# Rescheduling the gating-branch GELU and layer-norm statistics inside the triangular-inverse levels

A Trainium2 kernel in raw Bass, reviewed for correctness before it was run.

## The reference

~~~python
import math
import jax, jax.numpy as jnp
from jax import lax
import numpy as np
D_MODEL = 1024
BATCH = 1
SEQ = 512
DEPTH = 1
CHUNK = 64
D_MIX = D_MODEL
GM_GROUPS = 8
GM_GROUP_DIM = 64
GM_WIDTH = GM_GROUPS * GM_GROUP_DIM
GM_BLOCK = 128
DN_HEADS = 4
DN_HEAD_DIM = 128
DN_WIDTH = DN_HEADS * DN_HEAD_DIM
DN_CONV = 4
D_IN = 2 * GM_WIDTH + 4 * DN_WIDTH + 2 * DN_HEADS
D_FF = 2816
EPS = 1e-6
def rmsnorm(x, g):
    xf = x.astype(jnp.float32)
    y = xf * lax.rsqrt(jnp.mean(xf * xf, axis=-1, keepdims=True) + EPS)
    return (y * g.astype(jnp.float32)).astype(x.dtype)
def layernorm(x, g, b):
    xf = x.astype(jnp.float32)
    mu = jnp.mean(xf, axis=-1, keepdims=True)
    var = jnp.mean(jnp.square(xf - mu), axis=-1, keepdims=True)
    y = (xf - mu) * lax.rsqrt(var + EPS)
    return (y * g.astype(jnp.float32) + b.astype(jnp.float32)).astype(x.dtype)
def l2norm(x):
    return x * lax.rsqrt(jnp.sum(x * x, axis=-1, keepdims=True) + EPS)
def swiglu(x, w_gate, w_up, w_down):
    return (jax.nn.silu(x @ w_gate) * (x @ w_up)) @ w_down
def chunk_causal_mask(n):
    c = jnp.arange(n) // CHUNK
    return c[None, :] <= c[:, None]
def spatial_gating(u, v, w_s, b_s, ln_g, ln_b):
    B, T, _ = v.shape
    v = layernorm(v, ln_g, ln_b)
    nb = T // GM_BLOCK
    vb = v.reshape(B, nb, GM_BLOCK, GM_GROUPS, GM_GROUP_DIM)
    w = jnp.where(chunk_causal_mask(GM_BLOCK)[None], w_s, 0.0).astype(v.dtype)
    mixed = jnp.einsum('gij,bnjgc->bnigc', w, vb) + b_s.T[:, :, None].astype(v.dtype)
    return u * mixed.reshape(B, T, GM_WIDTH)
def causal_dwconv(x, w):
    K, C = w.shape
    return lax.conv_general_dilated(
        x, w[:, None, :].astype(x.dtype), window_strides=(1,), padding=[(K - 1, 0)],
        dimension_numbers=('NWC', 'WIO', 'NWC'), feature_group_count=C)
def gated_delta_rule(q, k, v, beta, g):
    B, T, H, Dk = q.shape
    Dv = v.shape[-1]
    C = CHUNK
    N = T // C
    scale = Dk ** -0.5
    def to_chunks(t):
        return t.reshape(B, N, C, H, *t.shape[3:]).swapaxes(2, 3)
    q, k, v = to_chunks(q * scale), to_chunks(k), to_chunks(v)
    beta, g = to_chunks(beta), to_chunks(g)
    g = jnp.cumsum(g, axis=-1)
    tri = jnp.tril(jnp.ones((C, C), bool))
    strict = jnp.tril(jnp.ones((C, C), bool), -1)
    decay = jnp.exp(jnp.where(tri, g[..., :, None] - g[..., None, :], -jnp.inf))
    k_beta = k * beta[..., None]
    v_beta = v * beta[..., None]
    L = jnp.where(strict, jnp.einsum('bnhid,bnhjd->bnhij', k_beta, k) * decay, 0.0)
    eye = jnp.eye(C, dtype=L.dtype)
    rhs = jnp.concatenate([v_beta, k_beta * jnp.exp(g)[..., None]], axis=-1)
    sol = lax.linalg.triangular_solve(L + eye, rhs, left_side=True, lower=True,
                                      unit_diagonal=True)
    u_c, w_c = sol[..., :Dv], sol[..., Dv:]
    attn = jnp.where(tri, jnp.einsum('bnhid,bnhjd->bnhij', q, k) * decay, 0.0)
    g_last = g[..., -1]
    k_dec = k * jnp.exp(g_last[..., None] - g)[..., None]
    q_dec = q * jnp.exp(g)[..., None]
    xs = tuple(jnp.moveaxis(t, 1, 0) for t in (q_dec, k_dec, u_c, w_c, attn, g_last))
    def step(S, inp):
        qd, kd, uc, wc, a, gl = inp
        v_new = uc - jnp.einsum('bhcd,bhde->bhce', wc, S)
        o = jnp.einsum('bhcd,bhde->bhce', qd, S) + jnp.einsum('bhij,bhje->bhie', a, v_new)
        S = S * jnp.exp(gl)[..., None, None] + jnp.einsum('bhcd,bhce->bhde', kd, v_new)
        return S, o
    S0 = jnp.zeros((B, H, Dk, Dv), q.dtype)
    _, o = lax.scan(step, S0, xs)
    return jnp.moveaxis(o, 0, 1).swapaxes(2, 3).reshape(B, T, H, Dv)
def first_inputs(seed: int = 0) -> dict:
    key = jax.random.key(seed)
    ks = jax.random.split(key, 24)
    f32 = jnp.float32
    L = DEPTH
    def nrm(k, shape, scale):
        return jax.random.normal(k, shape, f32) * scale
    def gain(k, shape):
        return 1.0 + 0.05 * jax.random.normal(k, shape, f32)
    dt = jnp.exp(jax.random.uniform(ks[13], (L, DN_HEADS), f32, math.log(1e-3), math.log(1e-1)))
    return {
        "x": jax.random.normal(ks[0], (BATCH, SEQ, D_MODEL), f32),
        "ffn1_norm": gain(ks[1], (L, D_MODEL)),
        "ffn1_w_gate": nrm(ks[2], (L, D_MODEL, D_FF), D_MODEL ** -0.5),
        "ffn1_w_up": nrm(ks[3], (L, D_MODEL, D_FF), D_MODEL ** -0.5),
        "ffn1_w_down": nrm(ks[4], (L, D_FF, D_MODEL), D_FF ** -0.5),
        "mix_norm": gain(ks[5], (L, D_MODEL)),
        "w_in": nrm(ks[6], (L, D_MODEL, D_IN), D_MODEL ** -0.5),
        "gm_ln_g": gain(ks[7], (L, GM_WIDTH)),
        "gm_ln_b": nrm(ks[8], (L, GM_WIDTH), 0.02),
        "gm_w_s": nrm(ks[9], (L, GM_GROUPS, GM_BLOCK, GM_BLOCK), GM_BLOCK ** -0.5),
        "gm_b_s": 1.0 + nrm(ks[10], (L, GM_GROUPS, GM_BLOCK), 0.1),
        "dn_conv_w": nrm(ks[11], (L, DN_CONV, 3 * DN_WIDTH), DN_CONV ** -0.5),
        "dn_a_log": jnp.log(jax.random.uniform(ks[12], (L, DN_HEADS), f32, 1.0, 16.0)),
        "dn_dt_bias": dt + jnp.log(-jnp.expm1(-dt)),
        "dn_norm": gain(ks[14], (L, DN_HEAD_DIM)),
        "w_out": nrm(ks[15], (L, D_MIX, D_MODEL), D_MIX ** -0.5),
        "ffn2_norm": gain(ks[16], (L, D_MODEL)),
        "ffn2_w_gate": nrm(ks[17], (L, D_MODEL, D_FF), D_MODEL ** -0.5),
        "ffn2_w_up": nrm(ks[18], (L, D_MODEL, D_FF), D_MODEL ** -0.5),
        "ffn2_w_down": nrm(ks[19], (L, D_FF, D_MODEL), D_FF ** -0.5),
        "final_norm": gain(ks[20], (D_MODEL,)),
    }
def first_block(x, ffn1_norm, ffn1_w_gate, ffn1_w_up, ffn1_w_down, mix_norm, w_in,
              gm_ln_g, gm_ln_b, gm_w_s, gm_b_s, dn_conv_w, dn_a_log, dn_dt_bias, dn_norm,
              w_out, ffn2_norm, ffn2_w_gate, ffn2_w_up, ffn2_w_down, final_norm):
    B, T, _ = x.shape
    split_at = [GM_WIDTH, 2 * GM_WIDTH, 2 * GM_WIDTH + 3 * DN_WIDTH,
                2 * GM_WIDTH + 4 * DN_WIDTH, 2 * GM_WIDTH + 4 * DN_WIDTH + DN_HEADS]
    for l in range(DEPTH):
        x = x + 0.5 * swiglu(rmsnorm(x, ffn1_norm[l]), ffn1_w_gate[l], ffn1_w_up[l], ffn1_w_down[l])
        h = rmsnorm(x, mix_norm[l])
        p = h @ w_in[l]
        u_a, v_a, qkv, z, b_raw, a_raw = jnp.split(p, split_at, axis=-1)
        y_a = spatial_gating(jax.nn.gelu(u_a), jax.nn.gelu(v_a), gm_w_s[l], gm_b_s[l],
                             gm_ln_g[l], gm_ln_b[l])
        qkv = jax.nn.silu(causal_dwconv(qkv, dn_conv_w[l])).astype(jnp.float32)
        q, k, v = jnp.split(qkv, 3, axis=-1)
        q = l2norm(q.reshape(B, T, DN_HEADS, DN_HEAD_DIM))
        k = l2norm(k.reshape(B, T, DN_HEADS, DN_HEAD_DIM))
        v = v.reshape(B, T, DN_HEADS, DN_HEAD_DIM)
        beta = jax.nn.sigmoid(b_raw.astype(jnp.float32))
        g = -jnp.exp(dn_a_log[l].astype(jnp.float32)) * jax.nn.softplus(
            a_raw.astype(jnp.float32) + dn_dt_bias[l].astype(jnp.float32))
        o = gated_delta_rule(q, k, v, beta, g)
        zg = jax.nn.silu(z.astype(jnp.float32)).reshape(B, T, DN_HEADS, DN_HEAD_DIM)
        y_b = (rmsnorm(o, dn_norm[l]) * zg).reshape(B, T, DN_WIDTH).astype(x.dtype)
        x = x + jnp.concatenate([y_a, y_b], axis=-1) @ w_out[l]
        x = x + 0.5 * swiglu(rmsnorm(x, ffn2_norm[l]), ffn2_w_gate[l], ffn2_w_up[l], ffn2_w_down[l])
    return rmsnorm(x, final_norm)
N_META = 16
BLOCK = 128
PAD = BLOCK - N_META
HEAD_DIM = 64
SB_HEADS = 8
SB_WIDTH = SB_HEADS * HEAD_DIM
SWA_Q_HEADS = 16
SWA_KV_HEADS = 2
SWA_GROUP = SWA_Q_HEADS // SWA_KV_HEADS
SWA_WIDTH = SWA_Q_HEADS * HEAD_DIM
SWA_KV_WIDTH = SWA_KV_HEADS * HEAD_DIM
WINDOW = 128
ROPE_THETA = 10000.0
RMS_EPS = 1e-6
SPLITS = (SB_WIDTH, SB_WIDTH, SB_WIDTH, SWA_WIDTH, SWA_KV_WIDTH, SWA_KV_WIDTH, SB_WIDTH, SWA_WIDTH, D_MODEL, D_MODEL)
IN_COLS = sum(SPLITS)
def rms_norm(x, g):
    xf = x.astype(jnp.float32)
    y = xf * lax.rsqrt(jnp.mean(xf * xf, axis=-1, keepdims=True) + RMS_EPS)
    return (y * g.astype(jnp.float32)).astype(x.dtype)
def rope(x, pos):
    half = HEAD_DIM // 2
    inv = ROPE_THETA ** (-jnp.arange(half, dtype=jnp.float32) / half)
    ang = pos.astype(jnp.float32)[:, None] * inv[None, :]
    cos = jnp.cos(ang)[None, :, None, :]
    sin = jnp.sin(ang)[None, :, None, :]
    x1 = x[..., :half].astype(jnp.float32)
    x2 = x[..., half:].astype(jnp.float32)
    out = jnp.concatenate([x1 * cos - x2 * sin, x2 * cos + x1 * sin], axis=-1)
    return out.astype(x.dtype)
def stick_breaking_attention(q, k, v, valid):
    B, L, H, d = q.shape
    scale = d ** -0.5
    outs = []
    for blk in range(L // BLOCK):
        q0 = blk * BLOCK
        end = q0 + BLOCK
        z = jnp.einsum('bqhd,bkhd->bhqk', q[:, q0:end], k[:, :end],
                       preferred_element_type=jnp.float32) * scale
        t = q0 + jnp.arange(BLOCK)
        s = jnp.arange(end)
        mask = (s[None, :] < t[:, None]) & valid[None, :end]
        log_beta = jax.nn.log_sigmoid(z)
        log_1m = jnp.where(mask, log_beta - z, 0.0)
        rev = lax.cumsum(log_1m, axis=3, reverse=True)
        suffix = jnp.concatenate([rev[..., 1:], jnp.zeros_like(rev[..., :1])], axis=-1)
        w = jnp.where(mask, jnp.exp(log_beta + suffix), 0.0)
        outs.append(jnp.einsum('bhqk,bkhd->bqhd', w.astype(v.dtype), v[:, :end]))
    return jnp.concatenate(outs, axis=1)
def sliding_window_sink_attention(q, k, v, sinks, valid):
    B, L, Hq, d = q.shape
    nb = L // BLOCK
    scale = d ** -0.5
    qb = q.reshape(B, nb, BLOCK, SWA_KV_HEADS, SWA_GROUP, d)
    def band(t):
        tb = t.reshape(B, nb, BLOCK, SWA_KV_HEADS, d)
        prev = jnp.pad(tb[:, :-1], ((0, 0), (1, 0), (0, 0), (0, 0), (0, 0)))
        return jnp.concatenate([prev, tb], axis=2)
    kb, vb = band(k), band(v)
    vblk = valid.reshape(nb, BLOCK)
    kvalid = jnp.concatenate([jnp.pad(vblk[:-1], ((1, 0), (0, 0)), constant_values=False), vblk], axis=1)
    scores = jnp.einsum('bnqhgd,bnkhd->bnhgqk', qb, kb,
                        preferred_element_type=jnp.float32) * scale
    diff = (BLOCK + jnp.arange(BLOCK))[:, None] - jnp.arange(2 * BLOCK)[None, :]
    mask = ((diff >= 0) & (diff < WINDOW))[None] & kvalid[:, None, :]
    scores = jnp.where(mask[None, :, None, None], scores, -jnp.inf)
    sink = sinks.astype(jnp.float32).reshape(SWA_KV_HEADS, SWA_GROUP)[None, None, :, :, None, None]
    sink = jnp.broadcast_to(sink, scores.shape[:-1] + (1,))
    probs = jax.nn.softmax(jnp.concatenate([scores, sink], axis=-1), axis=-1)[..., :-1]
    o = jnp.einsum('bnhgqk,bnkhd->bnqhgd', probs.astype(v.dtype), vb)
    return o.reshape(B, L, Hq * d)
def second_inputs(seed: int = 0) -> dict:
    key = jax.random.key(seed)
    ks = jax.random.split(key, 10)
    f32 = jnp.float32
    x = jax.random.normal(ks[0], (BATCH, SEQ, D_MODEL), f32)
    meta_tokens = jax.random.normal(ks[1], (N_META, D_MODEL), f32)
    norm_gain = 1.0 + 0.02 * jax.random.normal(ks[2], (DEPTH, D_MODEL), f32)
    w_in = jax.random.normal(ks[3], (DEPTH, D_MODEL, IN_COLS), f32) * D_MODEL ** -0.5
    w_branch_sb = jax.random.normal(ks[4], (DEPTH, SB_WIDTH, D_MODEL), f32) * SB_WIDTH ** -0.5
    w_branch_swa = jax.random.normal(ks[5], (DEPTH, SWA_WIDTH, D_MODEL), f32) * SWA_WIDTH ** -0.5
    w_out = jax.random.normal(ks[6], (DEPTH, D_MODEL, D_MODEL), f32) * D_MODEL ** -0.5
    attn_sinks = jax.random.normal(ks[7], (DEPTH, SWA_Q_HEADS), f32)
    final_norm_gain = 1.0 + 0.02 * jax.random.normal(ks[8], (D_MODEL,), f32)
    return {"x": x, "meta_tokens": meta_tokens, "norm_gain": norm_gain, "w_in": w_in,
            "w_branch_sb": w_branch_sb, "w_branch_swa": w_branch_swa, "w_out": w_out,
            "attn_sinks": attn_sinks, "final_norm_gain": final_norm_gain}
def second_block(x, meta_tokens, norm_gain, w_in, w_branch_sb, w_branch_swa, w_out, attn_sinks, final_norm_gain):
    B = x.shape[0]
    meta = jnp.broadcast_to(meta_tokens[None].astype(x.dtype), (B, N_META, D_MODEL))
    pad = jnp.zeros((B, PAD, D_MODEL), x.dtype)
    h = jnp.concatenate([pad, meta, x], axis=1)
    L = h.shape[1]
    idx = jnp.arange(L)
    valid = idx >= PAD
    pos = idx - PAD
    offsets = [int(o) for o in np.cumsum(SPLITS)[:-1]]
    for l in range(DEPTH):
        xn = rms_norm(h, norm_gain[l])
        proj = xn @ w_in[l]
        sb_q, sb_k, sb_v, sw_q, sw_k, sw_v, sb_z, sw_z, g_sb, g_sw = jnp.split(proj, offsets, axis=-1)
        o_sb = stick_breaking_attention(sb_q.reshape(B, L, SB_HEADS, HEAD_DIM),
                                        sb_k.reshape(B, L, SB_HEADS, HEAD_DIM),
                                        sb_v.reshape(B, L, SB_HEADS, HEAD_DIM), valid).reshape(B, L, SB_WIDTH)
        q = rope(sw_q.reshape(B, L, SWA_Q_HEADS, HEAD_DIM), pos)
        k = rope(sw_k.reshape(B, L, SWA_KV_HEADS, HEAD_DIM), pos)
        o_sw = sliding_window_sink_attention(q, k, sw_v.reshape(B, L, SWA_KV_HEADS, HEAD_DIM),
                                             attn_sinks[l], valid)
        y_sb = (o_sb * jax.nn.silu(sb_z)) @ w_branch_sb[l]
        y_sw = (o_sw * jax.nn.silu(sw_z)) @ w_branch_swa[l]
        merged = jax.nn.sigmoid(g_sb) * y_sb + jax.nn.sigmoid(g_sw) * y_sw
        h = h + merged @ w_out[l]
    return rms_norm(h, final_norm_gain)[:, BLOCK:]
def setup_inputs(seed=0):
    out = dict(first_inputs(seed))
    for name, value in second_inputs(seed + 1).items():
        if name != "x":
            out[name + "_2"] = value
    return out
def reference(
    x, ffn1_norm, ffn1_w_gate, ffn1_w_up, ffn1_w_down, mix_norm, w_in, gm_ln_g, gm_ln_b, gm_w_s,
    gm_b_s, dn_conv_w, dn_a_log, dn_dt_bias, dn_norm, w_out, ffn2_norm, ffn2_w_gate, ffn2_w_up,
    ffn2_w_down, final_norm, meta_tokens_2, norm_gain_2, w_in_2, w_branch_sb_2, w_branch_swa_2,
    w_out_2, attn_sinks_2, final_norm_gain_2,
):
    x = first_block(
        x, ffn1_norm, ffn1_w_gate, ffn1_w_up, ffn1_w_down, mix_norm, w_in, gm_ln_g, gm_ln_b,
        gm_w_s, gm_b_s, dn_conv_w, dn_a_log, dn_dt_bias, dn_norm, w_out, ffn2_norm, ffn2_w_gate,
        ffn2_w_up, ffn2_w_down, final_norm,
    )
    return second_block(
        x, meta_tokens_2, norm_gain_2, w_in_2, w_branch_sb_2, w_branch_swa_2, w_out_2,
        attn_sinks_2, final_norm_gain_2,
    )
_drawn_inputs = setup_inputs
def setup_inputs(seed=0):
    import zlib
    import numpy as np
    out = dict(_drawn_inputs(seed))
    spreads = {}
    factors = {'gm_ln_g': 3.445,
     'gm_ln_b': 8.0,
     'dn_norm': 3.304,
     'ffn2_norm': 3.352,
     'norm_gain_2': 8.0,
     'attn_sinks_2': 8.0,
     'final_norm_gain_2': 2.702}
    for name, (base, spread) in spreads.items():
        noise = np.random.default_rng([zlib.crc32(name.encode()), seed]).standard_normal(out[name].shape)
        drawn = base * np.exp(spread * noise) if base else spread * noise
        out[name] = __import__('jax').numpy.asarray(drawn.astype(out[name].dtype))
    for name, factor in factors.items():
        out[name] = (out[name] * factor).astype(out[name].dtype)
    return out
~~~

## The kernel before

This version passed the check below.

Parts that the change does not touch are left out, as marked.

~~~python
from contextlib import ExitStack
import numpy as np
import concourse.bass as bass
from concourse import mybir
P = 128
F32 = mybir.dt.float32
F32R = mybir.dt.float32r
ALU = mybir.AluOpType
ACT = mybir.ActivationFunctionType
AX_X = mybir.AxisListType.X
T = 512
D = 1024
KD = D // P
TT = T // P
FF = 2816
FP = FF // (2 * P)
SLAB = 2048
SC = SLAB // KD
META = 16
TM = META + T
CH = 64
NC = T // CH
H = 4
LEVELS = 6
GG = 8
HD = 64
NEG = -1e30
V_FFN1, V_MIX, V_FFN2, V_FIN1, V_N2, V_DN, V_CONV = 0, 8, 16, 24, 32, 40, 41
ROWS = V_CONV + 48
V_FG2 = ROWS
N_FFN1 = 0
N_MIX = N_FFN1 + 3 * FP
MIX_SLABS = (4, 5, 6, 7, 8, 9, 2, 3, 0, 1, 10, 11)
# ... lines 34 to 37 left out
N_BR = N_P2 + len(P2_SLABS)
N_OUT2 = N_BR + 6
N_SLABS = N_OUT2 + 4
def constants():
# ... lines 42 to 66 left out
    ang = np.tile(inv, 4)[:, None] * np.arange(TM, dtype=np.float32)[None, :]
# ... lines 68 to 70 left out
def program(nc, a, out):
    with ExitStack() as ctx:
        sem = lambda name: ctx.enter_context(nc.semaphore(name))
# ... lines 74 to 132 left out
        Z = sb("Z", [P, H, T])
# ... lines 134 to 141 left out
        S = sb("S", [P, 2, T])
        vtok_at = cursor[0]
        vtok = sb("vtok", [P, TT, T])
        wsT_at = cursor[0]
        wsT = sb("wsT", [P, GG, P])
# ... lines 147 to 217 left out
        banks = [ctx.enter_context(nc.psum_tensor(f"bank{i}", [P, 512], F32)) for i in range(8)]
# ... lines 219 to 277 left out
        gate_w_done = sem("gate_w_done")
        gate_v_out = sem("gate_v_out")
        gate_v_gelu = sem("gate_v_gelu")
        ln_stats = sem("ln_stats")
        ln_root = sem("ln_root")
# ... lines 283 to 456 left out
        def _(pool):
# ... lines 458 to 476 left out
            n = N_MIX + 7
            assert N_SLABS % 2 and n % 2 == 0
            slabs(2, n)
            split(n, 0, n // 2 + 1)
# ... lines 481 to 494 left out
            for t in range(TT):
                nc.gpsimd.tensor_scalar(vtok[:, t], vtok[:, t], mv[:, t, 0:1], rln[:, t:t + 1], ALU.subtract, ALU.mult).then_inc(ln_applied, 1)
            for step, op in ((0, ALU.mult), (1, ALU.add)):
                for t in range(TT):
                    pool.wait_ge(ln_applied, 4 * step + t + 1)
                    nc.gpsimd.tensor_tensor(vtok[:, t], vtok[:, t], lnc[:, step], op).then_inc(ln_applied, 1)
            split(n + 3, 1, n // 2 + 2)
            slabs(n + 4, N_SLABS - 1)
            split(N_SLABS - 1, 0, N_SLABS // 2 + 1)
        @block.scalar
        def _(act):
            A = nc.scalar.activation
# ... lines 507 to 513 left out
            def root(q):
                act.preload_act_table_set("natural_log_exp_and_others")
                act.wait_ge(sums_mm, q + 1)
                A(rstd[:], banks[4][:], ACT.Ln, bias=epsc, scale=1.0 / D).then_inc(log_done, 1)
# ... lines 518 to 524 left out
            def ffn(base):
# ... lines 526 to 537 left out
                with act.Fori(1, FP) as i:
                    pair(i, True)
            act.preload_act_table_set("natural_log_exp_and_others")
            act.wait_ge(slab_loaded[0], 16)
            nc.scalar.copy(w_hi[:, 0], raw[:, 0]).then_inc(slab_high, 1)
# ... lines 543 to 551 left out
            for d in range(KD):
                high(0, d)
            for d in range(KD):
                square(0, d)
            root(0)
            act.wait_ge(meta_loaded, 16)
            A(meta_sq[:], meta_in[:], ACT.Square, accum_out=tiny[0:META, 0:1]).then_inc(meta_act, 1)
            act.wait_ge(meta_act, 1)
            A(tiny[0:META, 1:2], tiny[0:META, 0:1], ACT.Ln, bias=epsc[0:META], scale=1.0 / D).then_inc(meta_act, 1)
            act.wait_ge(meta_act, 2)
            A(tiny[0:META, 2:3], tiny[0:META, 1:2], ACT.Exp, scale=-0.5).then_inc(meta_act, 1)
            act.wait_ge(heads_loaded, 48)
            ffn(0)
            norm(1)
            act.wait_ge(mix_loaded, 80)
            nc.scalar.copy(wba_hi[:, 0:KD * 8], wba[:].rearrange("p k c -> p (k c)")).then_inc(ba_split, 1)
            act.preload_act_table(ACT.Silu)
            for j in range(12):
                if j == 8:
                    act.preload_act_table_set("natural_log_exp_and_others")
                    hp = lambda ap: ap.rearrange("p (h t) -> p h t", h=4)
                    ba = banks[5][:, 0:32].rearrange("p (t c) -> p c t", c=8)
                    act.wait_ge(ba_mm, 2)
                    A(hp(s_e), ba[:, 0:4], ACT.Exp, scale=-1.0).then_inc(decay_act, 1)
                    act.wait_ge(decay_dve, 2)
                    A(s_t, s_a, ACT.Abs).then_inc(decay_act, 1)
                    act.wait_ge(decay_act, 2)
                    A(s_t, s_t, ACT.Exp, scale=-1.0).then_inc(decay_act, 1)
                    act.wait_ge(decay_act, 3)
                    A(s_t, s_t, ACT.Ln, bias=1.0).then_inc(decay_act, 1)
                    A(s_ea[:, 0:4], hvec[:, 1], ACT.Exp).then_inc(decay_act, 1)
                    act.wait_ge(decay_dve, 7)
                    A(s_eg, s_c[:, 0], ACT.Exp).then_inc(decay_act, 1)
                    act.wait_ge(decay_dve, 9)
                    A(s_kd, s_kd, ACT.Exp).then_inc(decay_act, 1)
                    A(egl[:], s_c[:, 2:4], ACT.Exp).then_inc(decay_act, 1)
                    def l2_root(i):
                        act.wait_ge(len_mm, i + 1)
                        if i >= 2:
                            act.wait_ge(len_done, i - 1)
                        A(gs[:, i % 2], banks[4 + i % 2][:], ACT.Ln, bias=epsc).then_inc(len_root, 1)
                        act.wait_ge(len_root, 2 * i + 1)
                        A(gs[:, i % 2], gs[:, i % 2], ACT.Exp, scale=-0.5).then_inc(len_root, 1)
                    for i in range(9):
                        if i < 8:
                            act.wait_ge(qkv_done, i + 1)
                            if i >= 2:
                                act.wait_ge(len_mm, i - 1)
                            A(sq[:, i % 2], qkv[:, i], ACT.Square).then_inc(len_sq, 1)
                        if i:
                            l2_root(i - 1)
                    act.preload_act_table(ACT.Silu)
                act.wait_ge(conv_done, j + 1)
                A(qkv[:, j], hf[:, j % 2], ACT.Silu).then_inc(qkv_done, 1)
            act.preload_act_table_set("natural_log_exp_and_others")
            def gate_ev(j):
                t = j % 4
                act.wait_ge(eighths_used, 8 * (N_MIX + 6) + 4 * (j // 2) + 4)
                nc.scalar.mul(vtok[:, t, (j // 4) * SC:(j // 4 + 1) * SC], banks[(7, 0, 1, 7)[j // 2]][:, (j % 2) * SC:(j % 2 + 1) * SC],
                              rtok[:, t:t + 1]).then_inc(gate_v_out, 1)
            for h in range(H):
                act.wait_ge(g_rows_mm, h + 1)
                if h:
                    act.wait_ge(decay_arg, 2 * h)
                    act.wait_ge(g_rows_exp, h)
                else:
                    act.wait_ge(len_done, 8)
                nc.scalar.copy(gs[:, 0], banks[2][:]).then_inc(g_rows, 1)
                act.wait_ge(g_rows, h + 1)
                if h:
                    act.wait_ge(q_decayed, h)
                A(gs[:, 1], gs[:, 0], ACT.Exp).then_inc(g_rows_exp, 1)
                for part, bias in ((0, s_ngc), (1, s_c[:, 0])):
                    act.wait_ge(decay_arg, 2 * h + part + 1)
                    for p in range(4):
                        e = (sq, hf)[h % 2][:, part, p * P:(p + 1) * P]
                        A(e, e, ACT.Exp,
                          bias=bias[:, 4 * h + p:4 * h + p + 1]).then_inc(decay_exp, 1)
                for j in ((0, 1), (2, 3), (), (4, 5, 6, 7))[h]:
                    gate_ev(j)
            act.wait_ge(gate_v_out, 8)
            for t in range(TT):
                A(vtok[:, t], vtok[:, t], ACT.Gelu_apprx_tanh).then_inc(gate_v_gelu, 1)
            for g in range(2):
                if g:
                    act.wait_ge(ln_stats, 8)
                    A(rln[:], mv[:, :, 1], ACT.Ln, bias=epsc).then_inc(ln_root, 1)
                    act.wait_ge(ln_root, 1)
                    A(rln[:], rln[:], ACT.Exp, scale=-0.5).then_inc(ln_root, 1)
                for level in range(1, LEVELS):
                    for hh in range(2):
                        n = (g * (LEVELS - 1) + level - 1) * 2 + hh
                        act.wait_ge(mz_mm, n + 1)
                        if n >= 2:
                            act.wait_ge(zt_mm, n - 1)
                        nc.scalar.copy(Pp[:, hh], banks[hh][:]).then_inc(mz_out, 1)
            for h in range(H):
                act.wait_ge(w_mm, h + 1)
                nc.scalar.mul(kb[:, h], banks[6 + h % 2][:], -1.0).then_inc(neg_w_done, 1)
            for c in range(NC):
                if c >= 4:
                    act.wait_ge(ya_done, 4)
                    nc.scalar.copy(yh(c - 4), ya[:, c - 4]).then_inc(y_high, 1)
                act.wait_ge(uz_out, c + 1)
                if c < 4:
                    A(gs[:, c % 2], gs[:, c % 2], ACT.Gelu_apprx_tanh).then_inc(uz_act, 1)
                else:
                    A(zT[:, c - 4], zT[:, c - 4], ACT.Silu).then_inc(uz_act, 1)
            act.preload_act_table_set("natural_log_exp_and_others")
            for h in range(H + 2):
                if h < H:
                    act.wait_ge(o_out, h + 1)
                    if h >= 2:
                        act.wait_ge(o_sq_mm, h - 1)
                    A(sq[:, h % 2], vb[:, h], ACT.Square).then_inc(o_sq, 1)
                e = h - 1
                if 0 <= e < H:
                    act.wait_ge(o_sq_mm, e + 1)
                    if e >= 2:
                        act.wait_ge(o_normed, e - 1)
                    A(gs[:, e % 2], banks[4 + e % 2][:], ACT.Ln, bias=epsc, scale=1.0 / P).then_inc(o_root, 1)
                    act.wait_ge(o_root, 2 * e + 1)
                    A(gs[:, e % 2], gs[:, e % 2], ACT.Exp, scale=-0.5).then_inc(o_root, 1)
                e = h - 2
                if e >= 0:
                    act.wait_ge(yb_done, e + 1)
                    nc.scalar.copy(yh(4 + e), vb[:, e]).then_inc(y_high, 1)
            norm(2)
            ffn(2 * FP)
            for d in range(KD):
                high(3, d)
            for d in range(KD):
                act.wait_ge(sq_added, 24 + 2 * d)
                A(sq[:, 0], xT[:, d], ACT.Square).then_inc(sq_done, 1)
                A(sq[:, 1], xT[:, d], ACT.Square, scale=cols[:, V_FIN1 + d:V_FIN1 + d + 1]).then_inc(sq_done, 1)
            root(3)
            act.wait_ge(two_norms_dve, 2)
            A(gs[:, 1], gs[:, 1], ACT.Ln, bias=epsc, scale=1.0 / D).then_inc(two_norms_act, 1)
            act.wait_ge(two_norms_act, 1)
            A(gs[:, 1], gs[:, 1], ACT.Exp, scale=-0.5).then_inc(two_norms_act, 1)
            act.wait_ge(rtok_done, 2)
            for s in range(2):
                for t in range(TT):
                    if t % 2 == 0:
                        act.wait_ge(eighths_used, 8 * (N_P2 + 4 + s) + 2 * t + 4)
                    nc.scalar.mul(Vs[:, t, s * SC:(s + 1) * SC], banks[4 + t // 2][:, SC * (t % 2):SC * (t % 2) + SC], rtok[:, t:t + 1]).then_inc(v_out, 1)
                nc.scalar.copy(Vm[:, s * SC:(s + 1) * SC], banks[6][0:META, 0:SC]).then_inc(v_out, 1)
            act.wait_ge(vw_turned, 2)
            nc.scalar.copy(Vw[:].rearrange("p a b -> p (a b)"), banks[4][:]).then_inc(v_out, 1)
            nc.scalar.copy(Vwm[:], banks[6][0:META, 0:P]).then_inc(v_out, 1)
            act.preload_act_table_set("natural_log_exp_and_others")
            act.wait_ge(zm_mm, 1)
            A(sq[:, 0], banks[2][:], ACT.Abs).then_inc(zm_act, 1)
            act.wait_ge(zm_act, 1)
            A(sq[:, 0], sq[:, 0], ACT.Exp, scale=-1.0).then_inc(zm_act, 1)
            act.wait_ge(zm_act, 2)
            A(sq[:, 0], sq[:, 0], ACT.Ln, bias=1.0).then_inc(zm_act, 1)
            act.wait_ge(zm_dve, 1)
            for step in range(32 + 3):
                u = step
                if u < 32:
                    n = (u % 4 + 1) * P
                    act.wait_ge(z_mm, u + 1)
                    if u >= 2:
                        act.wait_ge(arg_done, u - 1)
                    A(sq[:, u % 2, 0:n], banks[u % 2][:, 0:n], ACT.Abs).then_inc(sp_act, 1)
                    act.wait_ge(sp_act, 3 * u + 1)
                    A(sq[:, u % 2, 0:n], sq[:, u % 2, 0:n], ACT.Exp, scale=-1.0).then_inc(sp_act, 1)
                    act.wait_ge(sp_act, 3 * u + 2)
                    A(sq[:, u % 2, 0:n], sq[:, u % 2, 0:n], ACT.Ln, bias=1.0).then_inc(sp_act, 1)
                u = step - 1
                if 0 <= u < 32:
                    n = (u % 4 + 1) * P
                    act.wait_ge(arg_done, u + 1)
                    A(unit_buf(u)[:, 0:n], unit_buf(u)[:, 0:n], ACT.Exp).then_inc(weights_done, 1)
                    if u % 4 == 3:
                        h = u // 4
# ... lines 729 to 744 left out
            for t in range(12):
                act.wait_ge(gates_out, t + 1)
                A(zs[:, t], zs[:, t], ACT.Silu).then_inc(zs_silu, 1)
            act.preload_act_table_set("exp_and_others")
            def tanh(m):
                act.wait_ge(gates_out, 12 + m + 1)
                A(gt(m), gt(m), ACT.Tanh, scale=0.5).then_inc(merge_tanh, 1)
            for step in range(32 + 3):
# ... lines 753 to 764 left out
                if 0 <= v < 32:
# ... lines 766 to 771 left out
                    else:
# ... lines 773 to 775 left out
                        nc.scalar.copy(w2[0:META, :, 0], b2[0:META, :, 0]).then_inc(weights2_out, 1)
                if step < 32 and (3 * step + 3) // 8 > 3 * step // 8:
                    tanh(3 * step // 8)
            act.wait_ge(pv2_mm, 32)
# ... lines 780 to 792 left out
            for half in range(2):
                for t in range(TT):
# ... lines 795 to 798 left out
                    if half:
                        if t == 0:
                            act.preload_act_table_set("natural_log_exp_and_others")
                        act.wait_ge(out_sum, t + 1)
                        A(tiny[:, 20 + t:21 + t], tiny[:, 16 + t:17 + t], ACT.Ln, bias=epsc, scale=1.0 / D).then_inc(out_root, 1)
# ... lines 804 to 806 left out
        def _(dve):
            V = nc.vector
# ... lines 809 to 928 left out
                    dve.wait_ge(ba_mm, 1)
                    V.tensor_tensor(baf[:], banks[4][0:8, :], rstd[0:8, :], ALU.mult).then_inc(decay_dve, 1)
                if j == 7:
                    hp = lambda ap: ap.rearrange("p (h t) -> p h t", h=4)
                    head4 = lambda ap: ap.unsqueeze(2).to_broadcast([P, 4, 4])
                    ba = banks[5][:, 0:32].rearrange("p (t c) -> p c t", c=8)
                    dve.wait_ge(ba_mm, 2)
                    dve.wait_ge(decay_act, 1)
                    V.tensor_tensor(hp(s_a), ba[:, 4:8], head4(hvec[:, 0]), ALU.add).then_inc(decay_dve, 1)
                    V.tensor_scalar(s_e, s_e, 1.0, None, ALU.add).then_inc(decay_dve, 1)
                    dve.wait_ge(decay_dve, 3)
                    V.reciprocal(s_beta, s_e).then_inc(decay_dve, 1)
                    dve.wait_ge(decay_act, 5)
                    V.scalar_tensor_tensor(out=s_t, in0=s_a, scalar=0.0, in1=s_t, op0=ALU.max, op1=ALU.add).then_inc(decay_dve, 1)
                    dve.wait_ge(decay_dve, 5)
                    V.scalar_tensor_tensor(out=hp(s_g), in0=hp(s_t), scalar=-1.0, in1=head4(s_ea[:, 0:4]), op0=ALU.mult, op1=ALU.mult).then_inc(decay_dve, 1)
                    dve.wait_ge(cum_mm, 1)
                    V.tensor_copy(s_c.rearrange("p a b -> p (a b)"), banks[5][:, 0:64]).then_inc(decay_dve, 1)
                    dve.wait_ge(decay_dve, 7)
                    V.tensor_scalar(s_ngc, s_c[:, 0], -1.0, None, ALU.mult).then_inc(decay_dve, 1)
                    V.tensor_tensor(s_kd, s_c[:, 1], s_c[:, 0], ALU.subtract).then_inc(decay_dve, 1)
                    dve.wait_ge(decay_act, 6)
                    V.tensor_tensor(s_be, s_beta, s_eg, ALU.mult).then_inc(decay_dve, 1)
                if j == 9:
                    for i in range(8):
                        dve.wait_ge(len_root, 2 * i + 2)
                        V.scalar_tensor_tensor(out=qkv[:, i], in0=qkv[:, i], scalar=P ** -0.5 if i < 4 else 1.0, in1=gs[:, i % 2],
                                               op0=ALU.mult, op1=ALU.mult).then_inc(len_done, 1)
            dve.wait_ge(decay_act, 8)
            dve.wait_ge(decay_dve, 10)
            for h in range(H):
                at = slice(4 * h, 4 * h + 4)
                e = (sq, hf)[h % 2]
                dve.wait_ge(k_turned, h + 1)
                V.tensor_tensor(quarters(kb[:, h]), quarters(banks[5][:]), per_block(s_be[:, at]), ALU.mult).then_inc(k_tok_done, 1)
                V.tensor_tensor(quarters(kd[:, h]), quarters(banks[5][:]), per_block(s_kd[:, at]), ALU.mult).then_inc(k_tok_done, 1)
                dve.wait_ge(v_turned, h + 1)
                V.tensor_tensor(quarters(vb[:, h]), quarters(banks[6][:]), per_block(s_beta[:, at]), ALU.mult).then_inc(v_beta, 1)
                dve.wait_ge(decay_exp, 8 * h + 4)
                dve.wait_ge(kq_mm, h + 1)
                V.tensor_tensor(atT(h), banks[4][:], e[:, 0], ALU.mult).then_inc(qk_decayed, 1)
                dve.wait_ge(g_rows_exp, h + 1)
                V.tensor_tensor(qT(h), qT(h), gs[:, 1], ALU.mult).then_inc(q_decayed, 1)
                dve.wait_ge(decay_exp, 8 * h + 8)
                for p in range(4):
                    c = slice(p * P, (p + 1) * P)
                    ins = V.scalar_tensor_tensor(out=Lm(h)[:, c], in0=banks[3][:, c], scalar=s_beta[:, 4 * h + p:4 * h + p + 1], in1=e[:, 1, c],
                                                 op0=ALU.mult, op1=ALU.mult)
                ins.then_inc(l_done, 1)
            for g in range(2):
                for hh in range(2):
                    h = 2 * g + hh
                    dve.wait_ge(l_done, h + 1)
                    if g:
                        dve.wait_ge(zt_mm, 2 * (LEVELS - 1) - 1 + hh)
                    V.tensor_tensor(quarters(Mm[:, hh]), quarters(Lm(h)), over4(mixm[:, 6]), ALU.mult).then_inc(m_done, 1)
                    dve.wait_ge(m_done, (g * LEVELS) * 2 + hh + 1)
                    V.tensor_tensor(quarters(Tm[:, hh]), over4(ident), quarters(Mm[:, hh]), ALU.subtract).then_inc(t_init, 1)
                for hh in range(2):
                    h = 2 * g + hh
                    dve.wait_ge(m_turned, h + 1)
                    V.tensor_tensor(quarters(Z[:, h]), over4(ident), quarters(banks[2 + hh][:]), ALU.subtract).then_inc(z_done, 1)
                for level in range(LEVELS):
                    for hh in range(2 if level < LEVELS - 1 else 0):
                        h = 2 * g + hh
                        if level == 0:
                            dve.wait_ge(m_turned, h + 1)
                            dve.wait_ge(t_init, h + 1)
                        else:
                            dve.wait_ge(mz_mm, (g * (LEVELS - 1) + level - 1) * 2 + hh + 1)
                        V.tensor_tensor(quarters(Mm[:, hh]), quarters(Lm(h)), over4(mixm[:, 7 + level]), ALU.mult).then_inc(m_done, 1)
                    for hh in range(2 if level else 0):
                        h = 2 * g + hh
                        n = (g * (LEVELS - 1) + level - 1) * 2 + hh
                        dve.wait_ge(zt_mm, n + 1)
                        if level == 1:
                            dve.wait_ge(z_done, g * 2 * LEVELS + hh + 1)
                        V.tensor_tensor(Z[:, h], Z[:, h], banks[2 + hh][:], ALU.subtract).then_inc(z_done, 1)
                        if level < LEVELS - 1:
                            V.tensor_tensor(Tm[:, hh], Tm[:, hh], banks[4 + hh][:], ALU.subtract).then_inc(t_done, 1)
                    if g == 0 and level in (2, 3):
                        dve.wait_ge(gate_v_gelu, TT)
                        for t in range(2 * level - 4, 2 * level - 2):
                            V.bn_stats(st6[:, t], vtok[:, t]).then_inc(ln_stats, 1)
                    if g == 0 and level == 4:
                        dve.wait_ge(ln_stats, 4)
                        for t in range(TT):
                            V.bn_aggr(mv[:, t], st6[:, t]).then_inc(ln_stats, 1)
            for m in range(4):
                dve.wait_ge(gate_mm, m + 1)
                V.tensor_tensor(quarters(ya[:, m]), quarters(banks[m][:]), over4(bs[:, m]), ALU.add).then_inc(gate_mixed, 1)
            def ya_low(m):
                dve.wait_ge(y_high, m + 1)
                V.tensor_tensor(yl(m), ya[:, m], yh(m).bitcast(F32), ALU.subtract).then_inc(y_split, 1)
            for c in range(NC):
                r = slice(CH * (c % 2), CH * (c % 2) + CH)
                dve.wait_ge(vnew_mm, c + 1)
                V.tensor_copy(vnew[r], banks[4][r]).then_inc(vnew_done, 1)
                if c < NC - 1:
                    dve.wait_ge(state_mm, c + 1)
                    if c == 0:
                        V.tensor_copy(S[:, 1], banks[5][:]).then_inc(state_done, 1)
                    else:
                        dve.wait_ge(state_done, c)
                        for h in range(H):
                            hc = slice(h * P, (h + 1) * P)
                            ins = V.scalar_tensor_tensor(out=S[:, (c + 1) % 2, hc], in0=S[:, c % 2, hc],
                                                         scalar=egl[:, c % 2, 4 * h + c // 2:4 * h + c // 2 + 1], in1=banks[5][:, hc],
                                                         op0=ALU.mult, op1=ALU.add)
                        ins.then_inc(state_done, 1)
                if 1 <= c <= 4:
                    dve.wait_ge(uz_act, c)
                    dve.wait_ge(gate_mixed, c)
                    V.tensor_tensor(ya[:, c - 1], ya[:, c - 1], gs[:, (c - 1) % 2], ALU.mult).then_inc(ya_done, 1)
                if c > 4:
                    ya_low(c - 5)
                if c == NC - 1:
                    ya_low(3)
                    dve.wait_ge(chunk_out_mm, NC)
                    for h in range(H):
                        V.tensor_copy(vb[:, h], banks[h][:]).then_inc(o_out, 1)
                dve.wait_ge(eighths_used, 8 * (N_MIX + 8) + 4 * c + 4)
                if 2 <= c < 4:
                    dve.wait_ge(ya_done, c - 1)
                V.tensor_tensor(gs[:, c % 2] if c < 4 else zT[:, c - 4], banks[6 + c % 2][:], rstd[:], ALU.mult).then_inc(uz_out, 1)
            for h in range(H + 1):
                if h < H:
                    dve.wait_ge(o_root, 2 * h + 2)
                    V.scalar_tensor_tensor(out=vb[:, h], in0=vb[:, h], scalar=cols[:, V_DN:V_DN + 1], in1=gs[:, h % 2],
                                           op0=ALU.mult, op1=ALU.mult).then_inc(o_normed, 1)
                    dve.wait_ge(o_normed, h + 1)
                    dve.wait_ge(uz_act, 4 + h + 1)
                    V.tensor_tensor(vb[:, h], vb[:, h], zT[:, h], ALU.mult).then_inc(yb_done, 1)
                e = h - 1
                if e >= 0:
                    dve.wait_ge(y_high, 4 + e + 1)
                    dve.wait_ge(yb_done, e + 1)
                    V.tensor_tensor(yl(4 + e), vb[:, e], yh(4 + e).bitcast(F32), ALU.subtract).then_inc(y_split, 1)
            for m in range(KD + 1):
                if m < KD:
                    dve.wait_ge(eighths_used, 8 * N_OUT1 + 4 * m + 4)
                    V.tensor_tensor(xT[:, m], xT[:, m], banks[m % 4][:], ALU.add).then_inc(x_ready, 1)
                if m:
                    norm_step(2, m - 1)
            ffn(2 * FP, N_FFN2, 2)
            for d in range(KD):
                add_squares(d)
            dve.wait_ge(rstd_done, 4)
            V.tensor_tensor(gs[:, 1], banks[5][:], rstd[:], ALU.mult).then_inc(two_norms_dve, 1)
            dve.wait_ge(two_norms_dve, 1)
            V.tensor_tensor(gs[:, 1], gs[:, 1], rstd[:], ALU.mult).then_inc(two_norms_dve, 1)
            V.memset(factor[:, 0:META], 1.0).then_inc(factor_done, 1)
            dve.wait_ge(two_norms_act, 2)
            V.tensor_tensor(factor_t, rstd[:], gs[:, 1], ALU.mult).then_inc(factor_done, 1)
            dve.wait_ge(factor_done, 2)
            for j in range(4):
                dve.wait_ge(eighths_used, 8 * N_P2 + 4 * j + 4)
                V.scalar_tensor_tensor(out=Qs[:, j], in0=banks[j][:], scalar=0.125, in1=factor_t, op0=ALU.mult, op1=ALU.mult).then_inc(qk_out, 1)
                if j == 0:
                    token_factor(2)
            for j in range(6):
                dst = Ks[:, j] if j < 4 else kraw[:] if j == 4 else vwf
                dve.wait_ge(eighths_used, 8 * (N_P2 + 2) + 4 * j + 4 if j < 4 else 8 * (N_P2 + 6) + 4 * (j - 4) + 4)
                if j == 4:
                    dve.wait_ge(sq_done, 40)
# ... lines 1094 to 1155 left out
            for u in range(32 + 4):
                if u < 32:
# ... lines 1158 to 1174 left out
                    if u % 4 == 3:
# ... lines 1176 to 1178 left out
                        V.tensor_tensor(wm[:, h % 2].rearrange("p (a b) -> p a b", a=4), argm[:].rearrange("p (j t h m) -> p j h t m", j=4, t=4, h=2)[:, h // 2, h % 2],
                                        ctok[:, 4 * h:4 * h + 4].unsqueeze(2).to_broadcast([P, 4, META]), ALU.subtract).then_inc(argm_done, 1)
                if u < 32 and (3 * u + 3) // 8 > 3 * u // 8:
                    gate_ev(3 * u // 8)
                if u >= 10 and u % 8 == 2:
                    j = (u - 10) // 8
                    dve.wait_ge(pvm_mm, 2 * j + 2)
# ... lines 1186 to 1191 left out
            for step in range(32 + 4):
# ... lines 1193 to 1215 left out
                if 0 <= v < 32:
# ... lines 1217 to 1228 left out
                    ins.then_inc(weights2_done, 1)
                if step < 32 and (3 * step + 3) // 8 > 3 * step // 8:
                    if step < 3:
                        dve.wait_ge(sb_gated, 4)
                    gate_ev(12 + 3 * step // 8)
                if step >= 7 and step % 4 == 3:
                    j = (step - 7) // 4
                    dve.wait_ge(pv2_mm, 4 * j + 4)
# ... lines 1237 to 1273 left out
        def _(pe):
# ... lines 1275 to 1279 left out
            def feature_steps(n, f, k0, k1, bank):
                slot = n % 2
                if k0 == 0 and f == 0:
                    pe.wait_ge(slab_split, n + 1)
                for k in range(k0, k1):
# ... lines 1285 to 1309 left out
            def ffn(base, n0, q):
                def pair(i, first):
                    for part, freed in ((0, gate_out), (1, up_out)):
                        slot = (n0 + part) % 2
                        pe.wait_ge(slab_split, n0 + 2 * i + part + 1)
                        if first and part == 0:
                            first_tiles(q, n0)
                            continue
                        for f in range(2):
# ... lines 1319 to 1322 left out
                            for k in range(KD):
# ... lines 1324 to 1326 left out
                                if k % 2:
                                    ins.then_inc(eighths_used, 1)
                            if first and f == 0:
                                stat(q)
                pair(0, True)
# ... lines 1332 to 1336 left out
                def down(m, slot, first, last):
                    pe.wait_ge(slab_split, n1 + m + 1)
                    pe.wait_ge(inner_split, base + 2 * m + 2)
                    for d in range(KD):
                        if first and d == 4:
                            pe.wait_ge(gate_out, base + 2 * FP)
                            pe.wait_ge(up_out, base + 2 * FP)
                        for kk in range(2):
                            c = kk * D + d * P
                            at = slice(2 * m + kk, 2 * m + kk + 1) if isinstance(m, int) else bass.ds(2 * m + kk, 1)
                            ins = three(banks[(d + 4) % 8][:], w_hi[:, slot, c:c + P], w_lo[:, slot, c:c + P],
                                        h_hi[:, at, :].rearrange("p a t -> p (a t)"), h_lo[:, at, :].rearrange("p a t -> p (a t)"),
                                        first and kk == 0, last and kk == 1)
                        ins.then_inc(eighths_used, 1)
                down(0, n1 % 2, True, False)
# ... lines 1352 to 1441 left out
            def gate_tile(j):
# ... lines 1443 to 1447 left out
                elif j == 6:
                    pe.wait_ge(gate_v_out, 2)
                token_tile(n, t, banks[(7, 0, 1, 7)[j // 2]], SC * (j % 2))
            pair = [slice(p * P, (p + 1) * P) for p in range(4)]
# ... lines 1452 to 1455 left out
            for h in range(H):
# ... lines 1457 to 1479 left out
                for j in ((2, 3), (4,), (5,), (6, 7))[h]:
                    gate_tile(j)
            pe.wait_ge(gate_v_out, 8)
            for g in range(2):
                for hh in range(2):
# ... lines 1485 to 1490 left out
                    ins.then_inc(m_turned, 1)
                for level in range(1, LEVELS):
                    last = level == LEVELS - 1
                    for hh in range(2):
                        h = 2 * g + hh
                        n = (g * (LEVELS - 1) + level - 1) * 2 + hh
                        pe.wait_ge(m_done, (g * LEVELS + level) * 2 + hh + 1)
                        pe.wait_ge(z_done, (g * LEVELS + level - 1) * 2 + hh + 1)
                        if n >= 2:
                            pe.wait_ge(mz_out, n - 1)
# ... lines 1501 to 1503 left out
                    for hh in range(2):
                        h = 2 * g + hh
                        n = (g * (LEVELS - 1) + level - 1) * 2 + hh
                        pe.wait_ge(mz_out, n + 1)
                        if level > 1:
                            pe.wait_ge(t_done, (g * (LEVELS - 2) + level - 2) * 2 + hh + 1)
                        elif g:
                            pe.wait_ge(t_done, 2 * (LEVELS - 2))
# ... lines 1512 to 1530 left out
            for m in range(4):
                for t in range(TT):
                    for half in range(2):
                        r = slice(CH * half, CH * half + CH)
                        ins = mm1(banks[m][r, t * P:(t + 1) * P], vtok[:, t, m * P + CH * half:m * P + CH * half + CH], wsT[:, 2 * m + half], start=True, stop=True)
                ins.then_inc(gate_mm, 1)
            pe.wait_ge(neg_w_done, 4)
# ... lines 1538 to 1607 left out
            def key_tile(n, f, b):
                for half in range(2):
                    hc = slice(264 * half, 264 * half + 264)
                    for k in range(KD):
                        c = k * SC + f * P
                        ins = three(banks[b + half][:, 0:264], w_hi[:, n % 2, c:c + P], w_lo[:, n % 2, c:c + P], xn_hi[:, k, hc], xn_lo[:, k, hc], k == 0, k == KD - 1)
                        if half and k % 2:
                            ins.then_inc(eighths_used, 1)
            def value_tile(n, t, o, f0, width, incs):
                c = slice(0, P) if t is None else slice(META + t * P, META + (t + 1) * P)
                for k in range(KD):
# ... lines 1619 to 1621 left out
                    ins = mm1(o, xn_lo[:, k, c], w_hi[:, n % 2, w], start=False, stop=k == KD - 1)
                    if incs and (k + 1) % (KD // incs) == 0:
                        ins.then_inc(eighths_used, 1)
            for j in range(4):
# ... lines 1626 to 1693 left out
            for step in range(32 + 3):
# ... lines 1695 to 1723 left out
                if 0 <= u < 32:
# ... lines 1725 to 1732 left out
                    for b in range(t + 1):
                        ins = mm1(banks[4][r, t * P:(t + 1) * P], Vs[:, b, hc], wT[:, u % 2, b * P:(b + 1) * P],
                                  start=t == 0 and b == 0, stop=False, skip_group_check=True)
                    ins.then_inc(pv_mm, 1)
                    if t == 3:
# ... lines 1738 to 1821 left out
            for s in range(4):
                n = N_OUT2 + s
                pe.wait_ge(slab_split, n + 1)
                for t in range(TT):
                    o, c = out_bank(s, t), slice(t * P, (t + 1) * P)
                    for i in range(2):
                        mm1(o[:, i * P:(i + 1) * P], xT[:, 2 * s + i, c], ident, start=s % 2 == 0 and i == 0, stop=False, skip_group_check=True)
                    for k in range(KD):
                        if s == 0 and t == 0:
                            pe.wait_ge(merged_split, k + 1)
                        w = slice(k * SC, (k + 1) * SC)
# ... lines 1833 to 1837 left out
INPUTS = ("x", "ffn1_norm", "ffn1_w_gate", "ffn1_w_up", "ffn1_w_down", "mix_norm", "w_in", "gm_ln_g", "gm_ln_b", "gm_w_s",
# ... lines 1839 to 1841 left out
def kernel(**inputs):
# ... lines 1843 to 1848 left out
    for name, value in given.items():
        value = np.ascontiguousarray(value)
        arrays[f"in_{name}_dram"] = value
        aps[name] = nc.dram_tensor(f"in_{name}_dram", value.shape, mybir.dt.from_np(value.dtype), kind="ExternalInput").ap()
    out = nc.dram_tensor("out_0_dram", (1, T, D), F32, kind="ExternalOutput").ap()
# ... lines 1854 to 1857 left out
~~~

## The change

The change moves the four GELU passes over `vtok` from before the triangular-inverse loop to just after the first level's PSUM copies of head group 0. The tensor engine then gets its first `Pp` operands without waiting behind the GELUs and their table load. The vector engine's `bn_stats` move one level later, to levels 3 and 4, and `bn_aggr` moves to level 5, so they do not wait for the later GELU. An explicit table preload after the GELUs brings back the log/exp set early, ahead of the reciprocal root at the start of group 1.

~~~diff
--- before.py
+++ after.py
@@ -628,11 +628,8 @@
                         A(e, e, ACT.Exp,
                           bias=bias[:, 4 * h + p:4 * h + p + 1]).then_inc(decay_exp, 1)
                 for j in ((0, 1), (2, 3), (), (4, 5, 6, 7))[h]:
                     gate_ev(j)
-            act.wait_ge(gate_v_out, 8)
-            for t in range(TT):
-                A(vtok[:, t], vtok[:, t], ACT.Gelu_apprx_tanh).then_inc(gate_v_gelu, 1)
             for g in range(2):
                 if g:
                     act.wait_ge(ln_stats, 8)
                     A(rln[:], mv[:, :, 1], ACT.Ln, bias=epsc).then_inc(ln_root, 1)
@@ -644,8 +641,13 @@
                         act.wait_ge(mz_mm, n + 1)
                         if n >= 2:
                             act.wait_ge(zt_mm, n - 1)
                         nc.scalar.copy(Pp[:, hh], banks[hh][:]).then_inc(mz_out, 1)
+                    if g == 0 and level == 1:
+                        act.wait_ge(gate_v_out, 8)
+                        for t in range(TT):
+                            A(vtok[:, t], vtok[:, t], ACT.Gelu_apprx_tanh).then_inc(gate_v_gelu, 1)
+                        act.preload_act_table_set("natural_log_exp_and_others")
             for h in range(H):
                 act.wait_ge(w_mm, h + 1)
                 nc.scalar.mul(kb[:, h], banks[6 + h % 2][:], -1.0).then_inc(neg_w_done, 1)
             for c in range(NC):
@@ -1005,13 +1007,13 @@
                             dve.wait_ge(z_done, g * 2 * LEVELS + hh + 1)
                         V.tensor_tensor(Z[:, h], Z[:, h], banks[2 + hh][:], ALU.subtract).then_inc(z_done, 1)
                         if level < LEVELS - 1:
                             V.tensor_tensor(Tm[:, hh], Tm[:, hh], banks[4 + hh][:], ALU.subtract).then_inc(t_done, 1)
-                    if g == 0 and level in (2, 3):
+                    if g == 0 and level in (3, 4):
                         dve.wait_ge(gate_v_gelu, TT)
-                        for t in range(2 * level - 4, 2 * level - 2):
+                        for t in range(2 * level - 6, 2 * level - 4):
                             V.bn_stats(st6[:, t], vtok[:, t]).then_inc(ln_stats, 1)
-                    if g == 0 and level == 4:
+                    if g == 0 and level == 5:
                         dve.wait_ge(ln_stats, 4)
                         for t in range(TT):
                             V.bn_aggr(mv[:, t], st6[:, t]).then_inc(ln_stats, 1)
             for m in range(4):
~~~

## The check

The check is the build for the chip, then a run in the instruction-level simulator with its race detector on. The run must end, and the outputs must be finite and agree with the reference within bounds. The ways it can end:

A. it passes
B. a data race: two accesses to the same memory (SBUF, PSUM or DRAM) that nothing orders, a PSUM bank conflict among them
C. a semaphore race: a wait that different increments can meet, or an increment or clear that is not ordered with a wait and can change what the wait sees
D. deadlock or hang: instructions wait on each other for ever, whether the build finds the cycle, the simulator stops, or the run times out
E. NaN or inf turns up in an output or on the way
F. wrong values: finite, but they differ from the reference by more than the check allows
G. a read of memory that was never written or still holds another tile's data, or an access out of bounds
H. the build refuses the kernel: no space, an operand or instruction that the hardware rules do not allow, or a check of the builder such as low-precision accumulation
I. the chip stops the program with an error

## The review, before the run

**Deadlock across ACT, DVE and PE (the main risk of such a move).**
- ACT now does `mz_out` 1 and 2 (n = 0, 1), then the GELUs, then level 2.
- The GELUs wait only on `act.wait_ge(gate_v_out, 8)`. The eight increments come from ACT's own `gate_ev` calls: (0,1), (2,3), (), (4,5,6,7) gives 8. All of them precede the loop.
- PE at level 1 needs `mz_out` 1 and 2, which now arrive before the GELUs.
- PE's first multiply of level 2 needs `mz_out >= n - 1`, so 1 and 2. Its second needs 3 and 4, which come after the GELUs. No GELU waits on DVE or on a later PE step, so this only delays.
- DVE first waits for `gate_v_gelu >= TT` at level 3. By then ACT needs nothing more from DVE to have reached the GELUs.
- DVE reaches `bn_aggr` at level 5 after `zt_mm` 9 and 10, which need `mz_out` 9 and 10. ACT issues both at g = 0, level 5, before its group-1 `act.wait_ge(ln_stats, 8)`. There is no cycle.
- Pool's layer-norm application sits behind the root, which keeps its place in ACT's order. None of the visible waits in group 0's levels is on Pool's later slab work.

**Counts.**
- `range(2*level-6, 2*level-4)` gives t = 0,1 at level 3 and 2,3 at level 4, so there are four `bn_stats`.
- `ln_stats` is 4 at the wait and 8 after the four `bn_aggr`.
- `LEVELS = 6` and the DVE loop is `range(LEVELS)`, so `level == 5` is executed. PE's and ACT's `range(1, LEVELS)` contains level 1.
- `gate_v_gelu` is raised exactly four times, under `g == 0 and level == 1`.
- Only DVE raises `ln_stats` and only ACT raises `gate_v_gelu`, so no wait can be met by a different mix of increments.

**`vtok`.**
- `gate_ev` writes it, the GELU rewrites it in place after `gate_v_out >= 8`, and `bn_stats` reads it after `gate_v_gelu >= 4`.
- Pool rewrites it later. The chain GELU, `gate_v_gelu`, `bn_stats`, `ln_stats`, `ln_root` still orders Pool's writes if it waits for the root. That wait is in unchanged, omitted lines.

**The removed early wait.** The first `Pp` copies no longer follow an explicit ACT wait on `gate_v_out`.
- They wait for `mz_mm`, and PE executes `pe.wait_ge(gate_v_out, 8)` before its loop. The same order therefore holds through PE.
- Banks 0 and 1 were read by `gate_ev` 2 to 5 and are rewritten by PE only after that wait. ACT reads them again after `mz_mm`.
- If `Pp` shared storage with `gs` or another scratch buffer, the path through DVE's `g_rows_exp`, `m_done` and PE's `mz_mm` is the same as before.

**`st6`, `mv`, `rln`.** `bn_aggr` waits for all four statistics, and ACT reads `mv` after 8. The root then raises `ln_root` twice, as before. DVE's later place does not alter the access pairs.

**PSUM.** The GELUs and the statistics touch SBUF only, so no new bank pair arises.

**Activation tables.**
- Copies run under any set.
- The GELU has no explicit preload, as before, and relies on the automatic load.
- The new `preload_act_table_set("natural_log_exp_and_others")` follows the last GELU. The Trainium skill's "ScalarE: Activation LUTs" page says this set holds both exp and ln, so the group-1 Ln and Exp are covered.
- The next GELU, in the chunk loop, again has no preload and relied on the automatic load before the change too.

**Numerics and shapes.** Operands, functions and dtypes are identical; only positions move.

**Least trusted place.** The omitted Pool lines before the `tensor_scalar` on `vtok`, and the storage map behind `Pp`, `st6` and `vtok`. A hidden user that depended on the GELU finishing before the first `mz_out` would now race. No visible line does.

Chances: A 92%, B 3%, C 0.5%, D 2%, E 0.5%, F 1%, G 0.5%, H 0.5%, I 0%.

Forecast: A

## The result

The version passed the check.

## Which parts matter

Each of these was run through the same check:

- the change without its part at lines 632 to 634 (from `act.wait_ge(gate_v_out, 8)`) of the kernel before: failed with a data race ("RaceCondition: Single-core race (core 0) / READ(vtok_90) without proper synchronization with prior op WRITE(vtok_90) which is Activation instruction #189, but this READ is only synchronized with Activation instructions through #188. / Prior Instruction I-834 : ACT Activation wait:S[gate_v_out]>=8 out=[dt.float32@vtok_90_set:[[2048, 128], [1, 512]]] in=[dt.float32@vtok_90_set:[[2048, 128], [1, 512]], 0, 1, 0] func=ActivationFunctionType.Gelu_apprx_tanh  update:S[gate_v_gelu]++1")
- the change without its part at lines 648 to 648 (from `for h in range(H):`) of the kernel before: deadlocked ("DeadlockException: Deadlock detected! / simulate(): machine quiescent with 17 timeline(s) still parked — deadlock: /   core 0 I-227: parked on SemWait { wait: SyncWait { sync_type: semaphore, id: 111, ant_name: Some("slab_split"), wait_mode: sem_ge_imm, wait_value: Some(44), wait_reg: None }, receive_overhead_ns: 0 }")
- the change without its part at lines 1009 to 1013 (from `if g == 0 and level in (2, 3):`) of the kernel before: passed the check

## Why

The version passes because each move keeps the same producers ahead of the same waits. The runs with a part left out show which pieces carry this.

**The GELUs must be issued exactly once.**
- In the passing version they sit under `if g == 0 and level == 1`, so `gate_v_gelu` ends at 4 and DVE's `dve.wait_ge(gate_v_gelu, TT)` means all four are done.
- With the early block kept as well, the run failed with a race on `vtok`. The prior write is a GELU, Activation #189, and the unnamed read is ordered with Activation only through #188.
- The best fit is the late GELU reading what the early GELU wrote in place. `gate_v_out` reaches 8 at the last `gate_ev`, which comes just before the early GELUs. PE's wait before its loop also asks only for 8. Nothing on the path to the late block waits on `gate_v_gelu`.
- On that reading, ACT program order alone did not satisfy the detector. In the passing version the previous writer of `vtok` is `gate_ev`, and `act.wait_ge(gate_v_out, 8)` covers all eight of its writes.

**The GELUs must exist.**
- Without the new block, nothing raises `gate_v_gelu`, and the run deadlocked.
- In that run's code, DVE waits for it after its level-3 subtractions. ACT waits for `ln_stats` at 8 before group 1, and DVE supplies those counts only after its own wait.
- The printed waiter, on `slab_split` at 44, is downstream. FP is 2816/256 = 11, so N_MIX is 33 and Pool's `n` is 40. Pool writes `split(n + 3, 1, n // 2 + 2)`, slab 43, after the layer-norm lines. This fits if each slab raises the semaphore once. The engine of that waiter is not printed.

**No cycle between ACT and DVE.**
- ACT reaches the GELUs after `mz_out` 1 and 2, which need only level-1 products. PE's level 1 uses `m_done` and `z_done` from DVE's initial steps and level 0, all before DVE's wait.
- After the GELUs, ACT continues with level 2, so PE and DVE are only delayed.
- A slip would have been to put the GELU block after ACT's level-5 copies (not run). DVE would wait at level 3 having raised `m_done` to 2 + 2·4 = 10. PE's level 5 waits for 11, which DVE raises only at level 4. ACT would then wait on `mz_mm` for ever.

**Statistics.**
- `range(2 * level - 6, 2 * level - 4)` gives 0,1 at level 3 and 2,3 at level 4. `bn_aggr` at level 5 waits for `ln_stats` 4, and ACT waits for 8.
- The run with the old placement, levels 2, 3 and 4, also passed. The later placement is therefore not needed for correctness. The `gate_v_gelu` wait orders the reads in either place.
- Keeping the old ranges with the new level test would have given t = 2,3,4,5, of which 4 and 5 are outside the four tiles, leaving tiles 0 and 1 without statistics (not run).

**Log/exp root.** The `Ln` and `Exp` on `rln` keep their place at the start of group 1, behind `ln_stats` 8 and `ln_root` 1.

**Not settled.** No run shows whether the new `preload_act_table_set` is needed for correctness, nor whether the move saves time. Pool's wait before it rewrites `vtok` is in omitted lines; the pass covers it for this schedule.

## On a chip

The GELUs sit, as before, between users of the log/exp set with no explicit preload of their own. The Trainium skill's "ScalarE: Activation LUTs" page says a function missing from the active set gives wrong values without a fault, and that the compiler back end normally inserts the load; the simulator pass does not show that load on a chip. The gain in time is also open, since each switch of set costs about 2.7 µs by the same page and no timing is shown.

## The review in hindsight

The forecast was right. The deciding step was tracing what ACT needs before the GELUs, "ACT now does `mz_out` 1 and 2 (n = 0, 1), then the GELUs, then level 2", together with the finding that they wait only on ACT's own `gate_v_out`. The run with the old statistics levels supports this: DVE may wait as early as level 2 without a cycle.

The review also recorded that `gate_v_gelu` "is raised exactly four times". The two failing runs are the cases where the code would raise it eight times or not at all.

Two points could have been sharper. It did not work out that the later statistics were unnecessary for correctness. It also did not name the likely same-engine hazard between two ACT writers of `vtok` if the early block had stayed; a second GELU would also have changed the values.

## What to carry to other kernels

When a block of work moves within one engine's stream, check that it is deleted at the old place and present at the new one. Here a duplicate gave a race, most likely within one engine's own stream, and an omission gave a deadlock reported at a different semaphore downstream. For an in-place update, confirm that the wait covers the last writer, even when that writer is on the same engine. Then count what the consumer has already produced when it begins to wait, to see that the moved producer needs nothing later.
